# A change to a kernel

A Trainium2 kernel in Tile. Each change is traced through the code before it is run; then its result is given, and at the end why.

## The inputs

From the reference program:

~~~python
D_MODEL = 1024
BATCH = 1
SEQ = 512
DEPTH = 1
DEC_BATCH = 8
DEC_SEQ = 16
PAST_LEN = 256
CHUNK = 64
N_MEM = 256
NORM_EPS = 1e-6
Q_BLOCK = 128
GM_CHUNK = 128
GM_GROUPS = 8
GM_GROUP_DIM = D_MODEL // GM_GROUPS
D_GM = GM_GROUPS * GM_GROUP_DIM
MLA_HEADS = 8
Q_LORA = 384
KV_LORA = 256
NOPE_DIM = 128
ROPE_DIM = 64
V_DIM = 128
D_MLA = MLA_HEADS * V_DIM
ROPE_THETA = 10000.0
MLA_SCALE = (NOPE_DIM + ROPE_DIM) ** -0.5
MEM_HEADS = 4
MEM_HEAD_DIM = 256
D_MEM = MEM_HEADS * MEM_HEAD_DIM
MEM_SCALE = MEM_HEAD_DIM ** -0.5
N_BRANCH = 3
D_FF = -(-(8 * D_MODEL) // (3 * 256)) * 256
IN_SIZES = (D_GM, D_GM, Q_LORA, KV_LORA, ROPE_DIM, D_MEM, D_MODEL, D_MODEL, D_MODEL)
IN_SPLITS = tuple(np.cumsum(IN_SIZES)[:-1].tolist())
D_IN = sum(IN_SIZES)
kernel_name = 'hybrid_gmlp_mla_memory_stream_step'
_drawn_inputs = setup_inputs
def setup_inputs(seed: int = 0) -> dict:
    key = jax.random.key(seed)
    ks = iter(jax.random.split(key, 32))
    nrm = lambda shape, scale: jax.random.normal(next(ks), shape, jnp.float32) * scale
    gain = lambda shape: 1.0 + 0.01 * jax.random.normal(next(ks), shape, jnp.float32)
    L = DEPTH
    return {
        'x_prompt': nrm((BATCH, SEQ, D_MODEL), 1.0),
        'x_sample': nrm((DEC_BATCH, DEC_SEQ, D_MODEL), 1.0),
        'cache_mla_ckv': nrm((L, DEC_BATCH, PAST_LEN, KV_LORA), 1.0),
        'cache_mla_krope': nrm((L, DEC_BATCH, PAST_LEN, ROPE_DIM), 1.0),
        'cache_mem_k': nrm((L, DEC_BATCH, N_MEM, MEM_HEADS, MEM_HEAD_DIM), 1.0),
        'cache_mem_v': nrm((L, DEC_BATCH, N_MEM, MEM_HEADS, MEM_HEAD_DIM), 1.0),
        'mem_prompt': nrm((BATCH, N_MEM, D_MODEL), 1.0),
        'norm_mix_g': gain((L, D_MODEL)),
        'w_in': nrm((L, D_MODEL, D_IN), D_MODEL ** -0.5),
        'gm_norm_g': gain((L, D_GM)),
        'gm_ws': nrm((L, GM_GROUPS, GM_CHUNK, GM_CHUNK), GM_CHUNK ** -0.5),
        'gm_bs': nrm((L, GM_GROUPS, GM_CHUNK), 0.1),
        'mla_q_norm_g': gain((L, Q_LORA)),
        'mla_w_uq': nrm((L, Q_LORA, MLA_HEADS, NOPE_DIM + ROPE_DIM), Q_LORA ** -0.5),
        'mla_kv_norm_g': gain((L, KV_LORA)),
        'mla_w_uk': nrm((L, KV_LORA, MLA_HEADS, NOPE_DIM), KV_LORA ** -0.5),
        'mla_w_uv': nrm((L, KV_LORA, MLA_HEADS, V_DIM), KV_LORA ** -0.5),
        'mem_norm_g': gain((L, D_MODEL)),
        'mem_w_kv': nrm((L, D_MODEL, 2 * D_MEM), D_MODEL ** -0.5),
        'w_br_gm': nrm((L, D_GM, D_MODEL), D_GM ** -0.5),
        'w_br_mla': nrm((L, D_MLA, D_MODEL), D_MLA ** -0.5),
        'w_br_mem': nrm((L, D_MEM, D_MODEL), D_MEM ** -0.5),
        'w_out': nrm((L, D_MODEL, D_MODEL), D_MODEL ** -0.5),
        'norm_ffn_g': gain((L, D_MODEL)),
        'ffn_w_gate': nrm((L, D_MODEL, D_FF), D_MODEL ** -0.5),
        'ffn_w_up': nrm((L, D_MODEL, D_FF), D_MODEL ** -0.5),
        'ffn_w_down': nrm((L, D_FF, D_MODEL), D_FF ** -0.5),
        'final_norm_g': gain((D_MODEL,)),
    }
def setup_inputs(seed=0):
    import zlib
    import numpy as np
    out = dict(_drawn_inputs(seed))
    spreads = {}
    factors = {'norm_mix_g': 5.583,
     'gm_norm_g': 5.7,
     'mla_q_norm_g': 8.0,
     'mla_kv_norm_g': 5.836,
     'mem_norm_g': 5.735,
     'norm_ffn_g': 7.951,
     'final_norm_g': 6.235}
    for name, (base, spread) in spreads.items():
        noise = np.random.default_rng([zlib.crc32(name.encode()), seed]).standard_normal(out[name].shape)
        drawn = base * np.exp(spread * noise) if base else spread * noise
        out[name] = __import__('jax').numpy.asarray(drawn.astype(out[name].dtype))
    for name, factor in factors.items():
        out[name] = (out[name] * factor).astype(out[name].dtype)
    return out
~~~

## The kernel

This version passes the check below. Parts that the changes do not touch are left out, as marked.

~~~python
from contextlib import ExitStack
import numpy as np
import concourse.bacc as bacc
import concourse.bass as bass
import concourse.tile as tile
from concourse import mybir
from concourse.bass_utils import run_bass_kernel_spmd
F32 = mybir.dt.float32
F32R = mybir.dt.float32r
BF16 = mybir.dt.bfloat16
AF = mybir.ActivationFunctionType
ALU = mybir.AluOpType
AX = mybir.AxisListType
PSUM = bass.MemoryType.PSUM
T = 640
TP = 512
TS = 128
HN = 320
EPS = 1e-6
MLA_SCALE = 192 ** -0.5
MEM_SCALE = 1.0 / 16.0
GELU_C = float(np.sqrt(2.0 / np.pi))
DFF = 2816
# ... lines 24 to 39 stand in the diff
        self.tc, self.nc, self.a = tc, tc.nc, a
        self.pin = False
        self.pre = []
    def mm(self, out, l, r, start, stop):
        i = self.nc.tensor.matmul(out, lhsT=l, rhs=r, start=start, stop=stop)
        if self.pin:
            self.tc.keep_in_program_order(i)
    def tr(self, out, in_):
        with self.tc.high_priority(offset=TRPRIO):
            i = self.nc.tensor.transpose(out=out, in_=in_, identity=self.ident)
            if self.pin:
                self.tc.keep_in_program_order(i)
    def dma(self, out, in_):
        self.nc.sync.dma_start(out=out, in_=in_)
    def sub(self, out, a, b):
        self.nc.vector.tensor_tensor(out, a, b, op=ALU.subtract)
    def split(self, h, l, src, scale=None):
        if scale is None:
            self.nc.scalar.copy(h, src)
            self.sub(l, src, h.bitcast(F32))
        else:
            self.nc.scalar.activation(h, src, AF.Copy, scale=scale)
            self.nc.vector.scalar_tensor_tensor(l, src, scale, h.bitcast(F32), op0=ALU.mult, op1=ALU.subtract)
    def wload(self, ap, n):
        with self.tc.high_priority(offset=WPRIO):
            raw = self.wraw(ap, n)
            h, l = self.wsplit()
            self.split(h[:, :n], l[:, :n], raw[:, :n])
        return h, l
    def wsplit(self):
        self.wn = (self.wn + 1) % 3 if self.wx is not None else 0
        pool, bufs = (self.wx, 1) if self.wn == 2 else (self.wp, self.WB)
        return (pool.tile([128, 1024], F32R, tag="wh", bufs=bufs, name="wh"),
                pool.tile([128, 1024], F32R, tag="wl", bufs=bufs, name="wl"))
    def wraw(self, ap, n):
        raw = self.wp.tile([128, 1024], F32, tag="wr", bufs=self.WR, name="wr")
        self.dma(raw[:, :n], ap)
        return raw
    def psb(self):
        return self.pp.tile([128, 2, 512], F32, tag="b", bufs=self.PB["b"], name="psb")
    def psc(self):
        return self.pp.tile([128, 512], F32, tag="sc", bufs=self.PB["sc"], name="psc")
    def ptr(self):
        return self.pp.tile([128, 512], F32, tag="tr", bufs=self.PB["tr"], name="ptr")
    def ppv(self):
        if "pv" not in self.PB:
            return self.psc()
        return self.pp.tile([128, 512], F32, tag="pv", bufs=self.PB["pv"], name="ppv")
    def tmp(self):
        return self.tp.tile([128, T], F32, tag="tmp", bufs=4, name="tmp")
    def sm(self, n, tag):
        return self.tp.tile([128, n], F32, tag=tag, bufs=6, name=tag)
    def halves(self, t):
        return t.rearrange("p (a n) -> p a n", a=2)
    def lin(self, ps, w, xs, k0=0, kn=None, first=True, last=True):
        wh, wl = w
        kn = len(xs) if kn is None else kn
        for k in range(kn):
            xh, xl = xs[k0 + k]
            for i, (lw, rx) in enumerate(((wl, xh), (wh, xh), (wh, xl))):
                for s in range(2):
                    self.mm(ps[:, s, :HN], lw[:, 128 * k:128 * k + 128], rx[:, HN * s:HN * s + HN],
                            first and k == 0 and i == 0, last and k == kn - 1 and i == 2)
    def mm3(self, out, lh, ll, rh, rl, start, stop):
        self.mm(out, ll, rh, start, False)
        self.mm(out, lh, rh, False, False)
        self.mm(out, lh, rl, False, stop)
    def rstd_from(self, st, n, rows=128, scale=1.0):
# ... lines 108 to 113 left out
    def token_rstd(self, s, widths, D):
        st = self.ptr()
        o = 0
        for c, w in enumerate(widths):
            self.mm(st[:w, c:c + 1], s[:, o:o + w], self.ones[:, 0:1], True, True)
            o += w
        return self.rstd_from(st[:, :len(widths)], len(widths), scale=1.0 / D)
# ... lines 121 to 131 left out
    def softmax(self, ps, P, n, scale, norm=True):
        nc = self.nc
        nb = self.sm(1, "nb")
        nc.vector.reduce_max(nb, ps, axis=AX.X, negate=True)
        if scale != 1.0:
            nb2 = self.sm(1, "nb2")
            nc.vector.tensor_scalar(nb2, nb, scale, None, op0=ALU.mult)
            nb = nb2
        se = self.sm(1, "se")
        nc.scalar.activation(P, ps, AF.Exp, bias=nb, scale=scale, accum_out=se)
        rr = self.sm(1, "rr")
        nc.vector.reciprocal(rr, se)
        if norm:
            nc.vector.tensor_scalar(P, P, rr, None, op0=ALU.mult)
        return rr
    def scaled(self, out, ps):
        self.nc.vector.tensor_tensor(self.halves(out), ps[:, :, :HN], self.halves(self.rbc), op=ALU.mult)
    def g(self, i):
        return self.gvec[:, i:i + 1]
    def psum(self, **banks):
        if self.pp is not None:
            self.pp.release()
        self.PB = banks
        self.pp = self.tc.alloc_tile_pool(name="ps", bufs=1, space=PSUM, reuse_waits="tile")
# ... lines 156 to 161 left out
        self.wx, self.wn = None, 0
        cp = pool("const")
        self.wp = pool("wts")
        self.tp = pool("tmps")
        self.ap = pool("acc")
        self.pp = None
        self.psum(sc=6, tr=1, pv=1)
# ... lines 169 to 214 left out
    def mem_kv(self, x1, kv):
# ... lines 216 to 220 left out
        self.wx, self.wn = mp, 2
        w0 = self.wsplit()
        raw = self.wp.tile([128, 1024], F32, tag="wr", bufs=self.WR, name="wr")
# ... lines 224 to 234 left out
        ws = [w0]
# ... lines 236 to 245 left out
            out.append([kv.tile([128, 2, 256], F32R, name=f"{n}{h}") for n in ("kh", "kl", "vh", "vl")])
        self.xs = []
# ... lines 248 to 263 left out
        for m in range(8):
# ... lines 265 to 269 left out
            wait.append((m, ps))
# ... lines 271 to 284 left out
        for q in range(4):
            ps = [self.psc(), self.psc()]
            for kc in range(2):
                w = self.wload(a["w_kvv"][q][:, 1024 * kc:1024 * kc + 1024], 1024)
                for c in range(2):
                    for k in range(4):
                        wsl = slice(256 * k, 256 * k + 256)
                        cs = slice(128 * c, 128 * c + 128)
                        kk = 4 * kc + k
                        self.mm3(ps[c][:, :256], mh[:, kk, cs], ml[:, kk, cs], w[0][:, wsl], w[1][:, wsl], kk == 0, kk == 7)
            vr = self.tmp()
            for c in range(2):
                cs = slice(256 * c, 256 * c + 256)
# ... lines 298 to 309 left out
    def fill(self, n):
        for _ in range(n):
            if not self.line:
                return
            if not next(self.line[0], False):
                self.line.pop(0)
    def block(self, ap, done, nxt):
        w, ps = self.wnext, self.psb()
        if nxt is not None:
            raw, self.wnext = self.wraw(nxt, 1024), self.wsplit()
        for k in range(8):
            ws = slice(128 * k, 128 * k + 128)
            self.lin(ps, (w[0][:, ws], w[1][:, ws]), self.xs, k0=k, kn=1, first=k == 0, last=k == 7)
            if nxt is not None and k in WSTEP:
                ws = slice(256 * WSTEP.index(k), 256 * WSTEP.index(k) + 256)
                self.split(self.wnext[0][:, ws], self.wnext[1][:, ws], raw[:, ws])
            if k < 7:
                yield True
        done(ps)
    def mem_attn(self, kv, Kt):
# ... lines 330 to 335 stand in the diff
        nc.gpsimd.memset(qpad.bitcast(F32), 0.0)
        nc.gpsimd.memset(ppad.bitcast(F32), 0.0)
        self.dma(fold, a["fold"])
        self.omem = [self.ap.tile([128, T], F32, tag="acc", bufs=8, name="omem") for _ in range(8)]
        qs_ = {}
        def slot(pad, k, part):
            return pad[:, k, :].rearrange("p (g b s) -> p g b s", g=2, s=144)[:, :, :, 64 * part:64 * part + 16]
        def into(pad, k, src):
# ... lines 344 to 346 left out
        def q_done(h, d, ps):
            if d == 0:
                qs_[h] = (sp.tile([128, 2, 512], F32R, tag="qh", bufs=1, name="qh"),
                          sp.tile([128, 2, 512], F32R, tag="ql", bufs=1, name="ql"))
            q = self.tmp()
            nc.vector.tensor_tensor(q[:, TP:], ps[:, 1, TP - HN:HN], self.rbc[:, TP:], op=ALU.mult)
            into(qpad, d, q[:, TP:])
            def prompt():
                nc.vector.tensor_tensor(q[:, :HN], ps[:, 0, :HN], self.rbc[:, :HN], op=ALU.mult)
# ... lines 356 to 361 stand in the diff
                f()
            later.clear()
        def cache(src, scale=None):
            raw = sp.tile([128, 512], F32, tag="cr", bufs=4, name="cr")
            self.dma(raw.rearrange("p (k n) -> p k n", k=2), src)
            ch = sp.tile([128, 512], F32R, tag="ch", bufs=CB, name="ch")
            cl = sp.tile([128, 512], F32R, tag="cl", bufs=CB, name="cl")
            self.split(ch, cl, raw, scale)
            return ch, cl
        def windows(out, pad, src, fills, scale=None):
# ... lines 372 to 378 stand in the diff
                    w = pad[:, d, 576 * g + 128 * b:576 * g + 128 * b + 128]
                    cs = slice(256 * d, 256 * d + 256)
                    self.mm(out[:, 256 * g:256 * g + 256], w, ch[:, cs], b == 0 and d == 0, False)
                    self.mm(out[:, 256 * g:256 * g + 256], w, cl[:, cs], False, b == 3 and d == 1)
        def scores(h, i):
            kh, kl = Kt[h][:2]
            qh, ql = qs_[h]
            sc = self.psc()
# ... lines 387 to 389 left out
            P = sp.tile([128, 256], F32, tag="P", bufs=5, name="P")
            self.softmax(sc[:, :256], P, 256, 1.0)
            return P
        def flip(Ps):
            tr = self.ptr()
# ... lines 395 to 397 left out
            pth = sp.tile([128, 512], F32R, tag="pth", bufs=2, name="pth")
            ptl = sp.tile([128, 512], F32R, tag="ptl", bufs=2, name="ptl")
            self.split(pth, ptl, tr)
            return pth, ptl
        def values(h, qp, pt):
            vh, vl = Kt[h][2:]
            for d in range(2):
                pv = self.psc()
                for j in range(2):
                    ds_, js = slice(128 * d, 128 * d + 128), slice(256 * j, 256 * j + 256)
                    self.mm3(pv[:, :256], vh[:, j, ds_], vl[:, j, ds_], pt[0][:, js], pt[1][:, js], j == 0, j == 1)
                nc.scalar.copy(self.omem[2 * h + d][:, 256 * qp:256 * qp + 256], pv[:, :256])
        def out_sample(h, O):
            so = sp.tile([128, 2, 256], F32, tag="so", bufs=2, name="so")
            nc.scalar.copy(so.rearrange("p g n -> p (g n)"), O)
            def finish():
                tr = self.psc()
                for d in range(2):
                    for g in range(2):
                        self.mm(tr[:, 128 * d:128 * d + 128], so[:, g, 128 * d:128 * d + 128], fold[:, g, :], g == 0, g == 1)
                for d in range(2):
# ... lines 419 to 439 stand in the diff
            Ps = [scores(h, i) for i in range(2)]
            e = self.psc()
            for g in range(2):
                self.mm(e[:, :256], fold[:, g, :], so[:, g, :], g == 0, g == 1)
# ... lines 444 to 466 stand in the diff
    def split_o(self, raws, ob):
        out = []
        for r in raws:
            h = ob.tile([128, T], F32R, tag="o", bufs=16, name="oh")
            l = ob.tile([128, T], F32R, tag="o", bufs=16, name="ol")
            self.split(h, l, r)
            out.append((h, l))
        return out
    def merge(self, m, pg, z, first):
        nc = self.nc
        th = self.tmp()
        self.scaled(th, pg)
        nc.scalar.activation(th, th, AF.Tanh, scale=0.5)
        if first:
            self.acc[m] = self.ap.tile([128, T], F32, tag="acc", bufs=8, name="acc")
            nc.vector.scalar_tensor_tensor(self.halves(self.acc[m]), self.halves(th), 1.0, z, op0=ALU.add, op1=ALU.mult)
# ... lines 483 to 496 stand in the diff
            po = self.psb()
            self.lin(po, w, os_)
            self.merge(m, pg, po[:, :, :HN], first)
            for f in hooks.get(2 * m + 1, ()):
                f()
    def mla_consts(self, s2):
# ... lines 503 to 509 left out
        self.qabs = s2.tile([128, 2, 8, 8, 16], F32, name="qabs")
        self.qrs = s2.tile([128, 8, 8, 16], F32, name="qrs")
        self.krh = s2.tile([128, 2, TP], F32R, name="krh")
        self.krl = s2.tile([128, 2, TP], F32R, name="krl")
        for t in (self.qrs, self.krh.bitcast(F32), self.krl.bitcast(F32)):
            self.nc.gpsimd.memset(t, 0.0)
        self.dma(self.Ct, a["rope_c"])
        self.dma(self.St, a["rope_s"])
        self.dma(self.perm, a["perm"])
    def proj(self, tp, names):
# ... lines 520 to 535 stand in the diff
            if k == 0:
                nc.scalar.activation(s, r, AF.Square)
            else:
# ... lines 539 to 545 stand in the diff
        for k, r in enumerate(raws):
            nc.vector.scalar_tensor_tensor(r, r, self.g(gi + k), bc, op0=ALU.mult, op1=ALU.mult)
            self.split(*sp[k], r[:, :TP])
            nc.vector.tensor_copy(smp[:, k, :], r[:, TP:])
        return sp, smp
    def mem_branch(self, s2, ob):
        a = self.a
        tp = self.pool("s2t")
        self.mla_consts(s2)
        st = {}
# ... lines 556 to 578 stand in the diff
        for s in range(2):
            self.mm(pr[s][:, :HN], self.perm, kr[:, HN * s:HN * s + HN], True, True)
        rt = self.tmp()
        self.rope(rt[:, :HN], kr[:, :HN], pr[0][:, :HN], self.Ct[:, :HN], self.St[:, :HN])
        self.rope(rt[:, HN:TP], kr[:, HN:TP], pr[1][:, :TP - HN], self.Ct[:, HN:TP], self.St[:, HN:TP])
        v3 = lambda t: t.rearrange("p (b j) -> p b j", j=16)
        self.rope(v3(rt[:, TP:]), v3(kr[:, TP:]), v3(pr[1][:, TP - HN:HN]), *self.cs_sample())
        self.dma(a["krT_o"], rt[0:64, :])
# ... lines 587 to 595 left out
        nc.vector.tensor_tensor(out, perm, S, op=ALU.mult)
        nc.gpsimd.tensor_tensor(raw, raw, C, op=ALU.mult)
        nc.vector.tensor_tensor(out, out, raw, op=ALU.add)
    def sample_qn(self, s2, pr):
        nc, a = self.nc, self.a
        wn = self.wraw(a["w_uqn"][pr], 768)
        wk = self.wraw(a["w_ukT"][pr], 512)
        ps = self.psb()
        for hh in range(2):
# ... lines 605 to 608 left out
        for hh in range(2):
# ... lines 610 to 613 left out
    def sample_qr(self, pr):
# ... lines 615 to 620 left out
        qr = self.tmp()
# ... lines 622 to 626 left out
        for hh in range(2):
            rs = slice(64 * hh, 64 * hh + 64)
            nc.vector.tensor_copy(self.qrs[rs, :, 2 * pr + hh, :], v3(t[rs, :TS]))
    def sample_b(self, s4, b):
        nc, a = self.nc, self.a
        qabs, qrs = self.qabs, self.qrs
        ckf = s4.tile([128, 2, 272], F32, tag="ckf", bufs=2, name="ckf")
        krf = s4.tile([128, 272], F32, tag="krf", bufs=2, name="krf")
        ctm = s4.tile([128, 2, 256], F32, tag="ctm", bufs=2, name="ctm")
        bs = slice(16 * b, 16 * b + 16)
        self.dma(ckf[:, :, :256], a["ckvT"][b])
        self.dma(krf[:, :256], a["krT"][b])
# ... lines 639 to 645 stand in the diff
        nc.vector.tensor_copy(ntm, tn[:16, :256])
        sc = self.psc()
        for c in range(2):
            self.mm(sc[:, :272], qabs[:, c, b], ckf[:, c, :], c == 0, False)
# ... lines 650 to 718 stand in the diff
        self.rope(rt[:, :TP], qr[:, :TP], pm, self.Ct, self.St)
# ... lines 720 to 761 stand in the diff
            sc = self.psc()
# ... lines 763 to 773 stand in the diff
            else:
# ... lines 775 to 787 stand in the diff
        nc.vector.tensor_scalar(q, q, 0.044715, 1.0, op0=ALU.mult, op1=ALU.add)
        nc.vector.tensor_tensor(q, q, x, op=ALU.mult)
        nc.scalar.activation(q, q, AF.Tanh, scale=GELU_C)
        nc.vector.scalar_tensor_tensor(out, q, 1.0, x, op0=ALU.add, op1=ALU.mult)
    def gmlp(self, x2, r8, ob):
        nc, a = self.nc, self.a
        self.psum(b=3, sc=2)
        os_ = self.split_o(self.o, ob)
        self.xs = []
        for k in range(8):
# ... lines 798 to 813 stand in the diff
        wt = gp.tile([128, 8, 128], F32, name="wt")
        bd = gp.tile([128, 8, 128], F32, name="bd")
        self.dma(gg, a["gm_g"])
        self.dma(bs, a["gm_b"])
        self.dma(wt, a["gm_w"])
        self.dma(bd, a["gm_bd"])
        for t in (wt, bd):
            nc.gpsimd.affine_select(out=t, in_=t, pattern=[[0, 8], [1, 128]], compare_op=ALU.is_ge, fill=0.0,
                                    base=0, channel_multiplier=-1)
        def v_act(t, half):
            vs = vt[t][:, 512 * half:512 * half + 512]
            j = self.tmp()[:, :512]
            self.gelu2(vs, vs, j)
            nc.scalar.activation(j, vs, AF.Square, accum_out=ms[:, t, half:half + 1])
        vt = [gp.tile([128, 1024], F32, name=f"v{t}") for t in range(5)]
        ms = gp.tile([128, 5, 2], F32, name="msv")
        for q in range(4):
            pa, pb, pc = self.psb(), self.psb(), self.psc()
            pss = [pa[:, 0, :256], pa[:, 1, :256], pb[:, 0, :256], pb[:, 1, :256], pc[:, :256]]
            for kc in range(2):
                w = self.wload(a["w_v"][q][:, 1024 * kc:1024 * kc + 1024], 1024)
                for t in range(5):
                    ts_ = slice(128 * t, 128 * t + 128)
                    for k in range(4):
                        ws = slice(256 * k, 256 * k + 256)
                        kk = 4 * kc + k
# ... lines 840 to 846 left out
        us, og = [], []
        def u_block(m):
            w = self.wload(a["w_u"][m], 1024)
            ps = self.psb()
            self.lin(ps, w, self.xs)
            u = r8.tile([128, T], F32, tag="r", bufs=8, name="u")
            self.scaled(u, ps)
# ... lines 854 to 868 stand in the diff
        u_block(0)
        for t in range(3):
            v_act(t, 1)
        u_block(1)
        for t in range(3, 5):
            v_act(t, 1)
        ssum = self.sm(8, "ssum")
        nc.vector.tensor_reduce(ssum[:, :5], ms, axis=AX.X, op=ALU.add)
        r = self.rstd_from(ssum[:, :5], 5, scale=0.25 / 1024)
        rh = self.sm(8, "rh")
        nc.vector.tensor_scalar(rh[:, :5], r[:, :5], 0.5, None, op0=ALU.mult)
        for m in range(2, 8):
# ... lines 881 to 896 stand in the diff
        nc, a = self.nc, self.a
        ms = self.split_o(self.acc, ob)
        hs, s = [], self.rbc
        for m in range(8):
            w = self.wload(a["w_o"][m], 1024)
            ps = self.psb()
            self.lin(ps, w, ms)
            x = self.tmp()
# ... lines 905 to 916 left out
        fp = self.pool("ffn")
        self.wx, self.wn = fp, 2
        rb2 = self.halves(self.rbc)
        aps = []
        slots = [(self.ap, "acc", 8)] * 8 + [(ob, "o", 16)] * 16 + [(fp, "a", 20)] * 20
        for m in range(NF):
# ... lines 923 to 933 stand in the diff
            th = self.tmp()
            nc.scalar.activation(th, gs, AF.Tanh, scale=0.5)
            nc.vector.scalar_tensor_tensor(gs, th, 1.0, gs, op0=ALU.add, op1=ALU.mult)
            nc.gpsimd.tensor_tensor(gs, gs, self.rbc, op=ALU.mult)
            nc.vector.tensor_tensor(self.halves(gs), pu[:, :, :HN], self.halves(gs), op=ALU.mult)
            hl = []
            for _ in range(2):
                p, tg, bf = slots.pop(0)
                hl.append(p.tile([128, T], F32R, tag=tg, bufs=bf, name="a"))
# ... lines 943 to 946 left out
        for o, wdt in ((0, 384), (384, 256)):
# ... lines 948 to 953 left out
            for m in range(8):
# ... lines 955 to 957 left out
                for c0, cn in ((0, 8), (8, 8), (16, 6)):
                    w = self.wload(a["w_fd"][m][:, 128 * c0:128 * (c0 + cn)], 128 * cn)
                    for kk in range(cn):
                        ws = slice(128 * kk, 128 * kk + 128)
# ... lines 962 to 1003 left out
    wu, wv, wcq, wckv, wkr, wqm, ga, gb, gc = np.split(w_in, np.cumsum([1024, 1024, 384, 256, 64, 1024, 1024, 1024]), axis=1)
# ... lines 1005 to 1012 left out
    ws = i["gm_ws"][0]
    bd = np.zeros((128, 8, 128), np.float32)
# ... lines 1015 to 1022 left out
    ckv, kro = i["cache_mla_ckv"][0], i["cache_mla_krope"][0]
# ... lines 1024 to 1063 left out
    aps = {k: nc.dram_tensor("in_" + k, v.shape, F32, kind="ExternalInput").ap() for k, v in d.items()}
    for k, s in _OUT.items():
        aps[k] = nc.dram_tensor("out_" + k, s, F32, kind="ExternalOutput").ap()
# ... lines 1067 to 1071 left out
    ck = np.ascontiguousarray(r["ckvT_o"].T)
# ... lines 1073 to 1079 left out
~~~

## The check

Each version is built for the chip and then run in the instruction-level simulator with its race detector on. The run must end, and the outputs must be finite and agree with the reference within bounds. A version can fail by a data race, a semaphore race, a deadlock, NaN or inf, wrong values, a read of memory that it has not written, or a refusal by the build. The simulator fills memory that was never written with NaN and refuses most reads of bytes that still belong to an earlier tile. Tile gives a tile its slot at its first write; tiles of one tag take their slots in the order in which the code first writes them, while other ready work may be reordered; a deadlock over slots is found when the kernel is built. The race detector takes semaphore waits and drains, with what follows from them, as order. Queue order serves between TensorE's matmuls and transposes, except in the row-tile case below; on another engine it does not order a compute instruction's write after an earlier compute instruction's read, whatever the distance. It also counts as data races, when nothing orders them, two engines on one PSUM bank and 32-partition quadrant, reads included; two matmuls from different row tiles of one tiling mode into one bank and quadrant; and two Pool instructions in which different Q7 cores both read or both write the same 16 partitions, the cores being counted from each operand's start partition. A wait on an engine's compute instruction covers its earlier compute instructions. Most reads of SBUF or PSUM bytes last written under another tensor's name are refused, padding included.

## Change 1, to the kernel above

~~~diff
--- before.py
+++ after.py
@@ -24,16 +24,24 @@
 NF = DFF // 128
 WPRIO = 0
 TRPRIO = 0
-PLAN = (0, 1, 1, 1, 1, 2, 1, 1)
-FA = (1, 1, 1, 1, 1, 1, 1, 0)
-FM = (2, 1, 1, 1)
-FP = (1, 0, 1, 0, 1, 0, 1, 0)
-F0 = 0
-CB = 4
+ORDER = ('S00 S01 S02 S03 h h h S10 T00 T01 S11 T02 S12 h S13 T03 V00 h h T10 h h h T11 h h T12 h h T13 h h V10',
+         'S00 S01 S02 S03 h h h s T00 T01 S10 S11 s S13 T02 h S12 T03 h h V00 h s T10 s h h T11 h h s T12 h h T13 h h V10 s',
+         'S00 S01 S02 h S03 h s T01 s h s s T00 S10 S11 T02 h s S12 S13 T03 h h h s V00 s T10 h h h T11 h T12 s h T13 h h V10 h',
+         'S00 S01 s S03 S02 s s T03 T00 T01 s s S10 S11 T02 S13 s s V00 s s S12 T10 s T11 T13 s T12 s s s s s V10')
+SC3, TR3 = 5, 2
+LAGB = 0
+HOOKS = lambda rckv, nckv, cq, rcq, ncq: {0: [rckv], 1: [nckv], 2: [cq], 4: [rcq], 5: [ncq]}
+FILLS = ((0, 0, 0, 0, 0, 1, 0, 0, 0, 2, 1, 0, 1, 1, 0, 3, 0, 1, 2, 3, 1),
+         (0, 0, 0, 0, 1, 0, 0, 0, 1, 2, 0, 0, 2, 2, 1, 2, 1, 2, 0, 1, 1),
+         (0, 0, 0, 0, 1, 0, 0, 0, 1, 2, 0, 0, 1, 2, 1, 3, 0, 2, 0, 2, 1),
+         (0, 0, 0, 0, 0, 1, 0, 0, 0, 2, 1, 0, 1, 1, 0, 3, 0, 1, 2, 3, 1))
+CB, CU = 4, 2
+NPRE = 2
+WSTEP = (0, 2, 4, 6)
 MSQ = 2
 MLD = (4, 5, 6, 7)
 CU = 2
-WSTEP = (1, 3, 5, 7)
+WSTEP = (0, 2, 4, 6)
 G_MIX, G_MEM, G_Q, G_KV, G_FFN, G_FIN = 0, 8, 16, 19, 21, 29
 class Builder:
     def __init__(self, tc, a):
@@ -330,6 +338,7 @@
         nc, a = self.nc, self.a
         self.psum(b=2, sc=3, tr=1)
         sp = self.pool("s6")
+        self.t2 = self.pool("pre", "right")
         qpad = sp.tile([128, 2, 1152], F32R, name="qpad")
         ppad = sp.tile([128, 2, 1152], F32R, name="ppad")
         fold = sp.tile([128, 2, 128], F32, name="fold")
@@ -356,6 +365,10 @@
                 nc.vector.tensor_tensor(q[:, HN:TP], ps[:, 1, :TP - HN], self.rbc[:, HN:TP], op=ALU.mult)
                 self.split(qs_[h][0][:, d, :], qs_[h][1][:, d, :], q[:, :TP])
             later.append(prompt)
+        def pre_done(ps):
+            raw = self.tmp() if self.pre else self.t2.tile([128, T], F32, name="raw")
+            self.scaled(raw, ps)
+            self.pre.append(raw)
         later = []
         def catch_up():
             for f in later:
@@ -372,7 +385,7 @@
             for i in range(8):
                 g, b = i // 4, i % 4
                 self.fill(fills[i])
-                if fills is FA and i == CU:
+                if pad is qpad and i == CU:
                     catch_up()
                 ch, cl = cache(src[4 * g + b], scale)
                 for d in range(2):
@@ -419,21 +432,21 @@
                     nc.vector.tensor_copy(self.omem[2 * h + d][:, TP:], tr[:, 128 * d:128 * d + 128])
             return finish
         self.pin = True
-        aps = [a["w_qm"][m] for m in range(8)] + [a["w_kvq"][m] for m in range(2)] + [None]
+        aps = [a["w_qm"][m] for m in range(8)] + [a["w_kvq"][m] for m in range(NPRE)] + [None]
         self.wnext = self.wload(aps[0], 1024)
         self.pre = []
-        done = [lambda ps, m=m: q_done(m // 2, m % 2, ps) for m in range(8)] + [self.pre.append] * 2
-        self.line = [self.block(aps[m], done[m], aps[m + 1]) for m in range(10)]
+        done = [lambda ps, m=m: q_done(m // 2, m % 2, ps) for m in range(8)] + [pre_done] * NPRE
+        self.line = [self.block(aps[m], done[m], aps[m + 1]) for m in range(8 + NPRE)]
         self.fill(3)
         r = self.token_rstd(self.rbc, [128] * 5, 1024)
         nc.vector.tensor_copy(self.rtok[:, :5], r[:, :5])
         self.fill(4)
         self.replicate(r, 5, self.rbc)
-        self.fill(9 + F0)
+        self.fill(9 + FILLS[0][0])
         finish = lambda: None
         for h in range(4):
             S = self.psc()
-            windows(S, qpad, a["ck"][h], FA, MEM_SCALE)
+            windows(S, qpad, a["ck"][h], FILLS[h][1:9], MEM_SCALE)
             so = sp.tile([128, 2, 256], F32, tag="so", bufs=2, name="so")
             nc.scalar.copy(so.rearrange("p g n -> p (g n)"), S)
             finish()
@@ -444,23 +457,24 @@
             P = sp.tile([128, 256], F32, tag="P", bufs=5, name="P")
             self.softmax(e[:, :256], P, 256, 1.0)
             Ps += [scores(h, i) for i in range(2, 4)]
-            self.fill(FM[0])
+            self.fill(FILLS[h][9])
             p0 = flip(Ps[:2])
-            self.fill(FM[1])
+            self.fill(FILLS[h][10])
             tr = self.psc()
             for j in range(2):
                 self.tr(tr[:, 128 * j:128 * j + 128], P[:, 128 * j:128 * j + 128])
             for j in range(2):
                 into(ppad, j, tr[:, 128 * j:128 * j + 128])
-            self.fill(FM[2])
+            self.fill(FILLS[h][11])
             p1 = flip(Ps[2:])
             values(h, 0, p0)
             catch_up()
-            self.fill(FM[3])
+            self.fill(FILLS[h][12])
             values(h, 1, p1)
             O = self.psc()
-            windows(O, ppad, a["cv"][h], FP)
+            windows(O, ppad, a["cv"][h], FILLS[h][13:])
             finish = out_sample(h, O)
+        self.fill(99)
         finish()
         self.pin = False
         sp.release()
@@ -483,14 +497,18 @@
         else:
             nc.vector.scalar_tensor_tensor(self.halves(th), self.halves(th), 1.0, z, op0=ALU.add, op1=ALU.mult)
             nc.gpsimd.tensor_tensor(self.acc[m], self.acc[m], th, op=ALU.add)
-    def branch(self, n, os_, first=False, hooks={}):
+    def gate(self, n, m):
+        w = self.wload(self.a["w_g_" + n][m], 1024)
+        pg = self.psb()
+        self.lin(pg, w, self.xs)
+        return pg
+    def branch(self, n, os_, first=False, hooks={}, pg=None):
         a = self.a
         if first:
             self.acc = [None] * 8
         for m in range(8):
-            w = self.wload(a["w_g_" + n][m], 1024)
-            pg = self.psb()
-            self.lin(pg, w, self.xs)
+            if m or pg is None:
+                pg = self.gate(n, m)
             for f in hooks.get(2 * m, ()):
                 f()
             w = self.wload(a["w_br_" + n][m], 1024)
@@ -520,16 +538,16 @@
         raws = []
         for blk in names:
             if self.pre:
-                ps = self.pre.pop(0)
-            else:
-                w = self.wload(self.a["w_kvq"][blk], 1024)
-                ps = self.psb()
-                self.lin(ps, w, self.xs)
-            raw = tp.tile([128, T], F32, tag="raw", bufs=4, name="raw")
+                raws.append(self.pre.pop(0))
+                continue
+            w = self.wload(self.a["w_kvq"][blk], 1024)
+            ps = self.psb()
+            self.lin(ps, w, self.xs)
+            raw = tp.tile([128, T], F32, tag="raw", bufs=3, name="raw")
             self.scaled(raw, ps)
             raws.append(raw)
         return raws
-    def normed(self, raws, gi, tag):
+    def squared(self, raws):
         nc = self.nc
         s = self.tmp()
         for k, r in enumerate(raws):
@@ -539,7 +557,9 @@
                 q = self.tmp()
                 nc.scalar.activation(q, r, AF.Square)
                 nc.vector.tensor_tensor(s, s, q, op=ALU.add)
-        r5 = self.token_rstd(s, [128] * 5, 128 * len(raws))
+        return self.token_rstd(s, [128] * 5, 128 * len(raws))
+    def normed(self, raws, r5, gi, tag):
+        nc = self.nc
         bc = self.tmp()
         self.replicate(r5, 5, bc)
         sp, smp = self.sp[tag]
@@ -556,23 +576,28 @@
         def ckv():
             st["ckv"] = self.proj(tp, [0, 1])
             st["kr"] = self.proj(tp, [2])[0]
+        def rckv():
+            st["rkv"] = self.squared(st["ckv"])
         def nckv():
-            self.ckvn, self.ckvs = self.normed(st["ckv"], G_KV, "ckv")
+            self.ckvn, self.ckvs = self.normed(st["ckv"], st["rkv"], G_KV, "ckv")
             for k in range(2):
                 self.dma(a["ckvT_o"][128 * k:128 * k + 128, :], st["ckv"][k])
         def cq():
             self.rope_key(st["kr"])
             st["cq"] = self.proj(tp, [3, 4, 5])
+        def rcq():
+            st["rq"] = self.squared(st["cq"])
         def ncq():
-            self.cqn, self.cqs = self.normed(st["cq"], G_Q, "cq")
+            self.cqn, self.cqs = self.normed(st["cq"], st["rq"], G_Q, "cq")
         ckv()
         os_ = self.split_o(self.omem, ob)
-        hooks = {1: [nckv], 2: [cq], 4: [ncq]}
+        hooks = HOOKS(rckv, nckv, cq, rcq, ncq)
         for pr in range(4):
             hooks[7 + 2 * pr] = [lambda pr=pr: self.sample_qn(s2, pr)]
             hooks[8 + 2 * pr] = [lambda pr=pr: self.sample_qr(pr)]
         self.branch("mem", os_, first=True, hooks=hooks)
         tp.release()
+        self.t2.release()
     def rope_key(self, kr):
         nc, a = self.nc, self.a
         pr = [self.psc(), self.psc()]
@@ -639,7 +664,7 @@
         self.dma(ctm, a["ckvM"][b])
         nc.vector.tensor_copy(ckf[:, :, 256:272], self.ckvs[:, :, bs])
         nc.vector.tensor_copy(krf[:, 256:272], self.krs[:, bs])
-        tn = self.ptr()
+        tn = self.psc()
         for c in range(2):
             self.tr(tn[:16, 128 * c:128 * c + 128], self.ckvs[:, c, bs])
         ntm = s4.tile([16, 256], F32, tag="ntm", bufs=2, name="ntm")
@@ -650,69 +675,129 @@
         self.mm(sc[:, :272], qrs[:, b], krf, False, True)
         P = s4.tile([128, 272], F32, tag="P4", bufs=2, name="P4")
         self.softmax(sc[:, :272], P, 272, MLA_SCALE)
-        tr = self.ptr()
+        yield True
+        tr = self.psc()
         for j in range(2):
             self.tr(tr[:, 128 * j:128 * j + 128], P[:, 128 * j:128 * j + 128])
         self.tr(tr[:16, 256:384], P[:, 256:272])
         pt = s4.tile([128, 384], F32, tag="pt4", bufs=2, name="pt4")
         nc.scalar.copy(pt[:, :256], tr[:, :256])
         nc.scalar.copy(pt[:16, 256:384], tr[:16, 256:384])
-        ps = self.psb()
+        yield True
+        ps = self.psc()
         for c in range(2):
             cs = slice(128 * c, 128 * c + 128)
-            self.mm(ps[:, c, :128], ctm[:, 0, cs], pt[:, 0:128], True, False)
-            self.mm(ps[:, c, :128], ctm[:, 1, cs], pt[:, 128:256], False, False)
-            self.mm(ps[:, c, :128], ntm[:, cs], pt[:16, 256:384], False, True)
-        nc.scalar.copy(qabs[:, :, b].rearrange("p c h j -> p c (h j)"), ps[:, :, :128])
+            self.mm(ps[:, cs], ctm[:, 0, cs], pt[:, 0:128], True, False)
+            self.mm(ps[:, cs], ctm[:, 1, cs], pt[:, 128:256], False, False)
+            self.mm(ps[:, cs], ntm[:, cs], pt[:16, 256:384], False, True)
+        nc.scalar.copy(qabs[:, :, b].rearrange("p c h j -> p c (h j)"), ps[:, :256].rearrange("p (c n) -> p c n", c=2))
+    def sample_up(self):
+        for half in range(2):
+            wv = self.wraw(self.a["w_uv4"][half], 1024)
+            for hp in range(2):
+                po = self.psc()
+                for hh in range(2):
+                    for c in range(2):
+                        o = 512 * c + 256 * hp + 128 * hh
+                        self.mm(po[:, 128 * hh:128 * hh + 128].rearrange("p (b j) -> p b j", j=16), wv[:, o:o + 128],
+                                self.qabs[:, c, :, 4 * half + 2 * hp + hh, :], c == 0, c == 1)
+                for hh in range(2):
+                    self.nc.vector.tensor_copy(self.o[4 * half + 2 * hp + hh][:, TP:], po[:, 128 * hh:128 * hh + 128])
+                if half + hp < 2:
+                    yield True
+    def sample_steps(self, s4):
+        for b in range(0, 8, 2):
+            live = [self.sample_b(s4, b), self.sample_b(s4, b + 1)]
+            while live:
+                for g in list(live):
+                    if not next(g, False):
+                        live.remove(g)
+                    yield True
+        yield from self.sample_up()
     def mla(self, s2, r8):
-        nc, a = self.nc, self.a
-        self.psum(b=1, sc=4, tr=1, pv=1)
+        nc = self.nc
+        self.psum(sc=SC3, tr=TR3, pv=1)
         s4 = self.pool("s4", "right")
         s3 = self.pool("s3", "right")
         self.o = [r8.tile([128, T], F32, tag="r", bufs=8, name="omla") for _ in range(8)]
-        todo = [lambda b=b: self.sample_b(s4, b) for b in range(8)] + [self.sample_up]
-        nxt = self.mla_heads(0, s3)
+        self.pt3 = [s3.tile([128, 1664], F32R, name=n) for n in ("pth", "ptl")]
+        for t in self.pt3:
+            nc.gpsimd.memset(t[:, 1408:1536].bitcast(F32), 0.0)
+        self.w3 = self.wload(self.a["w_uqn"][0], 768)
+        nxt = {}
+        for _ in self.mla_heads(0, s3, nxt):
+            pass
+        self.pin = True
+        todo = self.sample_steps(s4)
         for pr in range(4):
-            for hh in range(2):
-                for _ in range(PLAN[2 * pr + hh]):
-                    todo.pop(0)()
-                self.mla_attn(pr, hh, s3, *nxt)
-            if pr < 3:
-                nxt = self.mla_heads(pr + 1, s3)
-        for f in todo:
-            f()
+            now, nxt = nxt, {}
+            heads = self.mla_heads(pr + 1, s3, nxt) if pr < 3 else iter(())
+            st = [self.mla_attn(pr, hh, s3, now) for hh in range(2)]
+            for tok in ORDER[pr].split():
+                if tok == "h":
+                    next(heads, False)
+                elif tok == "s":
+                    next(todo, False)
+                else:
+                    kind, hh, i = tok
+                    st[int(hh)][kind](int(i))
+            for _ in heads:
+                pass
+        for _ in todo:
+            pass
+        self.pin = False
         s3.release()
         s4.release()
-    def sample_up(self):
-        for half in range(2):
-            wv = self.wraw(self.a["w_uv4"][half], 1024)
-            for hh in range(4):
-                h = 4 * half + hh
-                po = self.psc()
-                for c in range(2):
-                    o = 512 * c + 128 * hh
-                    self.mm(po[:, :TS].rearrange("p (b j) -> p b j", j=16), wv[:, o:o + 128], self.qabs[:, c, :, h, :], c == 0, c == 1)
-                self.nc.vector.tensor_copy(self.o[h][:, TP:], po[:, :TS])
-    def mla_heads(self, pr, s3):
+    def pieces(self, ap, n, parts):
+        raw, w = self.wraw(ap, n), self.wsplit()
+        def go():
+            for i in range(parts):
+                cs = slice(n * i // parts, n * (i + 1) // parts)
+                self.split(w[0][:, cs], w[1][:, cs], raw[:, cs])
+                yield True
+        return w, go()
+    def mla_heads(self, pr, s3, out):
         nc, a = self.nc, self.a
-        wn = self.wload(a["w_uqn"][pr], 768)
-        ps = self.psb()
-        q = []
+        wn = self.w3
+        wk, more = self.pieces(a["w_uk"][pr], 896, 4)
+        out["q"], out["k"] = [], []
         for hh in range(2):
+            ps = self.psc()
             for k in range(3):
                 ws = slice(256 * k + 128 * hh, 256 * k + 128 * hh + 128)
-                self.mm3(ps[:, hh, :], wn[0][:, ws], wn[1][:, ws], *self.cqn[k], k == 0, k == 2)
+                self.mm3(ps, wn[0][:, ws], wn[1][:, ws], *self.cqn[k], k == 0, k == 2)
+                next(more, False)
+                if k < 2:
+                    yield True
             qh = s3.tile([128, TP], F32R, tag="qnh", bufs=2, name="qnh")
             ql = s3.tile([128, TP], F32R, tag="qnl", bufs=2, name="qnl")
-            self.split(qh, ql, ps[:, hh, :], MLA_SCALE)
-            q.append((qh, ql))
-        wk = self.wload(a["w_uk"][pr], 896)
+            self.split(qh, ql, ps, MLA_SCALE)
+            out["q"].append((qh, ql))
+            yield True
+        wv, more = self.pieces(a["w_uv"][pr], 512, 2)
         pq = self.psc()
         for k in range(3):
             ws = slice(128 * k, 128 * k + 128)
             self.mm3(pq, wk[0][:, ws], wk[1][:, ws], *self.cqn[k], k == 0, k == 2)
+            if k < 2:
+                next(more, False)
+                yield True
         qr = self.tmp()
         nc.scalar.copy(qr[:, :TP], pq)
+        yield True
+        def keys(hh):
+            ps = self.psc()
+            for c in range(2):
+                ws = slice(384 + 256 * c + 128 * hh, 384 + 256 * c + 128 * hh + 128)
+                self.mm3(ps, wk[0][:, ws], wk[1][:, ws], *self.ckvn[c], c == 0, c == 1)
+                if c < 1:
+                    yield True
+            kh = s3.tile([128, TP], F32R, tag="kh", bufs=2, name="kh")
+            kl = s3.tile([128, TP], F32R, tag="kl", bufs=2, name="kl")
+            self.split(kh, kl, ps)
+            out["k"].append((kh, kl))
+        yield from keys(0)
+        yield True
         pm = self.psc()
         self.mm(pm, self.perm, qr[:, :TP], True, True)
         rt = self.tmp()
@@ -720,42 +805,40 @@
         qrh = s3.tile([128, TP], F32R, tag="qrh", bufs=2, name="qrh")
         qrl = s3.tile([128, TP], F32R, tag="qrl", bufs=2, name="qrl")
         self.split(qrh, qrl, rt[:, :TP], MLA_SCALE)
-        ps = self.psb()
-        kk = []
-        for hh in range(2):
-            for c in range(2):
-                ws = slice(384 + 256 * c + 128 * hh, 384 + 256 * c + 128 * hh + 128)
-                self.mm3(ps[:, hh, :], wk[0][:, ws], wk[1][:, ws], *self.ckvn[c], c == 0, c == 1)
-            kh = s3.tile([128, TP], F32R, tag="kh", bufs=2, name="kh")
-            kl = s3.tile([128, TP], F32R, tag="kl", bufs=2, name="kl")
-            self.split(kh, kl, ps[:, hh, :])
-            kk.append((kh, kl))
-        wv = self.wload(a["w_uv"][pr], 512)
+        out["qr"] = (qrh, qrl)
+        yield True
+        yield from keys(1)
+        yield True
         vv = [(s3.tile([128, 4, 128], F32R, tag="vh", bufs=3, name="vh"),
                s3.tile([128, 4, 128], F32R, tag="vl", bufs=3, name="vl")) for _ in range(2)]
+        out["v"] = vv
+        more = iter(())
+        if pr < 3:
+            self.w3, more = self.pieces(a["w_uqn"][pr + 1], 768, 4)
         for jp in range(2):
-            ps = self.psb()
+            ps = self.psc()
             for jj in range(2):
                 js = slice(256 * jp + 128 * jj, 256 * jp + 128 * jj + 128)
                 for c in range(2):
                     ch, cl = self.ckvn[c]
-                    self.mm3(ps[:, jj, :256], ch[:, js], cl[:, js], wv[0][:, 256 * c:256 * c + 256], wv[1][:, 256 * c:256 * c + 256],
-                             c == 0, c == 1)
+                    self.mm3(ps[:, 256 * jj:256 * jj + 256], ch[:, js], cl[:, js],
+                             wv[0][:, 256 * c:256 * c + 256], wv[1][:, 256 * c:256 * c + 256], c == 0, c == 1)
+                next(more, False)
+                if jj < 1:
+                    yield True
             for hh in range(2):
                 self.split(vv[hh][0][:, 2 * jp:2 * jp + 2, :], vv[hh][1][:, 2 * jp:2 * jp + 2, :],
-                           ps[:, :, 128 * hh:128 * hh + 128])
-        return q, kk, vv, qrh, qrl
-    def mla_attn(self, pr, hh, s3, q, kk, vv, qrh, qrl):
+                           ps.rearrange("p (j n) -> p j n", j=2)[:, :, 128 * hh:128 * hh + 128])
+            if jp < 1:
+                yield True
+    def mla_attn(self, pr, hh, s3, m):
         nc = self.nc
-        h = 2 * pr + hh
-        qh, ql = q[hh]
-        kh, kl = kk[hh]
-        vh, vl = vv[hh]
-        pth = s3.tile([128, 1664], F32R, tag="pth", bufs=1, name="pth")
-        ptl = s3.tile([128, 1664], F32R, tag="ptl", bufs=1, name="ptl")
-        for t in (pth, ptl):
-            nc.gpsimd.memset(t[:, 1408:1536].bitcast(F32), 0.0)
-        for i in range(4):
+        pth, ptl = self.pt3
+        Ps = {}
+        def S(i):
+            qh, ql = m["q"][hh]
+            kh, kl = m["k"][hh]
+            qrh, qrl = m["qr"]
             n = 128 * (i + 1)
             N = max(256, n)
             qs = slice(128 * i, 128 * i + 128)
@@ -763,11 +846,13 @@
             self.mm3(sc[:, :N], qh[:, qs], ql[:, qs], kh[:, :N], kl[:, :N], True, False)
             self.mm3(sc[:, :N], qrh[:, qs], qrl[:, qs], self.krh[:, hh, :N], self.krl[:, hh, :N], False, False)
             self.mm(sc[:, n - 64:n], self.maskl, self.maskr, False, True)
-            P = s3.tile([128, TP], F32, tag="P", bufs=3, name="P")
-            self.softmax(sc[:, :n], P[:, :n], n, 1.0)
+            Ps[i] = s3.tile([128, n], F32, tag=f"P{i}", bufs=1, name="P")
+            self.softmax(sc[:, :n], Ps[i], n, 1.0)
+        def T(i):
+            n = 128 * (i + 1)
             tr = self.ptr()
             for j in range(i + 1):
-                self.tr(tr[:, 128 * j:128 * j + 128], P[:, 128 * j:128 * j + 128])
+                self.tr(tr[:, 128 * j:128 * j + 128], Ps[i][:, 128 * j:128 * j + 128])
             if i < 3:
                 dv = lambda t: t[:, 128 * i:128 * i + 384 * (i + 1)].rearrange("p (j n) -> p j n", n=384)[:, :, :128]
                 self.split(dv(pth), dv(ptl), tr[:, :n].rearrange("p (j n) -> p j n", n=128))
@@ -775,13 +860,16 @@
                 dv = lambda t: t[:, 384:1536].rearrange("p (j n) -> p j n", n=384)[:, :, :128]
                 self.split(dv(pth), dv(ptl), tr[:, :384].rearrange("p (j n) -> p j n", n=128))
                 self.split(pth[:, 1536:1664], ptl[:, 1536:1664], tr[:, 384:512])
-        pv = self.ppv()
-        for j in range(4):
-            i0 = min(j, 2)
-            o = 128 * i0 + 384 * j
-            w = 128 * (4 - i0)
-            self.mm3(pv[:, 128 * i0:], vh[:, j, :], vl[:, j, :], pth[:, o:o + w], ptl[:, o:o + w], j == 0, j == 3)
-        nc.scalar.copy(self.o[h][:, :TP], pv)
+        def V(_):
+            vh, vl = m["v"][hh]
+            pv = self.ppv()
+            for j in range(4):
+                i0 = min(j, 2)
+                o = 128 * i0 + 384 * j
+                w = 128 * (4 - i0)
+                self.mm3(pv[:, 128 * i0:], vh[:, j, :], vl[:, j, :], pth[:, o:o + w], ptl[:, o:o + w], j == 0, j == 3)
+            nc.scalar.copy(self.o[2 * pr + hh][:, :TP], pv)
+        return {"S": S, "T": T, "V": V}
     def gelu2(self, out, x, q):
         nc = self.nc
         nc.scalar.activation(q, x, AF.Square)
@@ -798,16 +886,21 @@
             n = self.tmp()
             self.dma(n, a["xT"][128 * k:128 * k + 128, :])
             self.split_x(x2, n, k)
-        for m in range(8):
+        zs = []
+        def br(m):
             w = self.wload(a["w_br_mla"][m], 1024)
             po = self.psb()
             self.lin(po, w, os_)
             z = r8.tile([128, T], F32, tag="r", bufs=8, name="z")
             nc.scalar.copy(self.halves(z), po[:, :, :HN])
-            w = self.wload(a["w_g_mla"][m], 1024)
-            pg = self.psb()
-            self.lin(pg, w, self.xs)
-            self.merge(m, pg, self.halves(z), False)
+            zs.append(z)
+        for m in range(LAGB):
+            br(m)
+        for m in range(8):
+            if LAGB + m < 8:
+                br(LAGB + m)
+            pg = self.gate("mla", m)
+            self.merge(m, pg, self.halves(zs[m]), False)
         gp = self.pool("gm")
         gg = gp.tile([128, 1024], F32, name="gg")
         bs = gp.tile([128, 8, 128], F32, name="bs")
@@ -854,15 +947,19 @@
             self.gelu2(u, u, self.tmp())
             us.append(u)
         def mix(m):
-            ps = self.psb()
+            if m % 2:
+                ps = [self.psc(), self.psc()]
+            else:
+                ps = self.psb()
+                ps = [ps[:, 0, :], ps[:, 1, :]]
             cs = slice(128 * m, 128 * m + 128)
             for n in range(4):
-                self.mm(ps[:, 0, 128 * n:128 * n + 128], vt[n][:, cs], wt[:, m, :], True, True)
-            self.mm(ps[:, 1, :TS], vt[4][:, cs], bd[:, m, :], True, True)
+                self.mm(ps[0][:, 128 * n:128 * n + 128], vt[n][:, cs], wt[:, m, :], True, True)
+            self.mm(ps[1][:, :TS], vt[4][:, cs], bd[:, m, :], True, True)
             t = self.tmp()
-            nc.vector.tensor_tensor(t[:, :TP].rearrange("p (n q) -> p n q", q=128), ps[:, 0, :].rearrange("p (n q) -> p n q", q=128),
+            nc.vector.tensor_tensor(t[:, :TP].rearrange("p (n q) -> p n q", q=128), ps[0].rearrange("p (n q) -> p n q", q=128),
                                     bs[:, m:m + 1, :].broadcast_to([128, 4, 128]), op=ALU.add)
-            nc.vector.tensor_tensor(t[:, TP:].rearrange("p (n q) -> p n q", q=16), ps[:, 1, :TS].rearrange("p (n q) -> p n q", q=16),
+            nc.vector.tensor_tensor(t[:, TP:].rearrange("p (n q) -> p n q", q=16), ps[1][:, :TS].rearrange("p (n q) -> p n q", q=16),
                                     bs[:, m:m + 1, 0:16].broadcast_to([128, 8, 16]), op=ALU.add)
             nc.vector.scalar_tensor_tensor(us[m], t, 0.5, us[m], op0=ALU.mult, op1=ALU.mult)
             og.extend(self.split_o([us[m]], ob))
@@ -881,16 +978,16 @@
             u_block(m)
             if m < 4:
                 for t in ((0, 1, 2), (3, 4))[m - 2]:
-                    nc.scalar.activation(vt[t], vt[t], AF.Copy, scale=rh[:, t:t + 1])
-                    nc.gpsimd.tensor_tensor(vt[t], vt[t], gg, op=ALU.mult)
+                    nc.gpsimd.scalar_tensor_tensor(vt[t], vt[t], rh[:, t:t + 1], gg, op0=ALU.mult, op1=ALU.mult)
             if m == 4:
                 self.dma(a["gmv_o"], vt[4])
             if m > 4:
                 mix(2 * m - 10)
                 mix(2 * m - 9)
+        pg = self.gate("gm", 0)
         mix(6)
         mix(7)
-        self.branch("gm", og)
+        self.branch("gm", og, pg=pg)
         gp.release()
         self.psum(b=3, tr=1, pv=1)
     def ffn(self, x3, ob):
@@ -923,11 +1020,12 @@
             w = self.wload(a["w_fg"][m], 1024)
             pg = self.psb()
             self.lin(pg, w, hs)
+            if m == 0:
+                r = self.token_rstd(s, [128] * 5, 1024)
             w = self.wload(a["w_fu"][m], 1024)
             pu = self.psb()
             self.lin(pu, w, hs)
             if m == 0:
-                r = self.token_rstd(s, [128] * 5, 1024)
                 self.replicate(r, 5, self.rbc)
             gs = self.tmp()
             nc.vector.tensor_tensor(self.halves(gs), pg[:, :, :HN], rb2, op=ALU.mult)
~~~

### Trace

1. Hunks in order.
   - Constants: `ORDER`, `SC3, TR3 = 5, 2`, `FILLS`, `NPRE`, `WSTEP`.
   - `mem_attn`: right-side pool "pre", `pre_done`, catch-up test by `pad is qpad`, new fill counts.
   - `gate` is factored out of `branch`.
   - `proj` takes finished SBUF raws, and tag "raw" drops from 4 to 3 slots. `normed` is split into `squared` and `normed`.
   - `sample_b` becomes a generator on `sc` banks. `sample_up` and `sample_steps` are generators.
   - `mla` interleaves heads, attention and samples. `pt3` is shared, and P has tags P0..P3 with one slot each.
   - `gmlp`: `br`, `mix` on `sc` for odd m, Pool `scalar_tensor_tensor`, early gate. `ffn`: earlier `token_rstd`.

2. Fill counts. A block needs 8 `next` calls: 7 yields, then the end. The first fills are 3+4+9+0 = 16, so blocks 0 and 1 finish. Rows 0 to 3 of `FILLS` each sum to 16, so ten blocks take exactly 80 calls and `fill(99)` finds an empty line. Each row has 21 entries: 0, 1:9, 9..12, 13:21.

3. Can `q_done` overwrite `qpad` while the current head still needs it? In row 0 the sum through index 12 is 5, and the eighth call comes at index 15, inside `windows(O, ppad, ...)`. Row 1 reaches 8 at index 13, row 2 at 14, row 3 at 15. All lie after `windows(S, qpad, ...)`. The second block ends at index 20, before the next head. `prompt` runs at i == 2 of the next qpad window, before `scores`, and after the old `qh` was last read.

4. Pre raws. Block 8 writes the t2 tile; block 9 finds `self.pre` non-empty and takes a `tmp` slot, held until `nckv`. Can four tmp slots run out? The `later` queue was cleared at i == 2 of head 3, so no q tile is held by then. `squared` adds s and q, making three. After that merge's th is short-lived and `normed` adds bc. The hidden body of `replicate` may add one, but s has by then been read by `token_rstd`. Four are not exceeded by the printed lines.

5. Tag "raw" has 3 slots. kr takes one; `cq` runs `self.rope_key(st["kr"])` before projecting [3, 4, 5], so kr is released ahead of the third raw's need. r5 is a small tile with six slots, used one hook later: 0→1 and 4→5. Hooks 7 and up do not collide with these.

6. Pool order for "pre". It opens on the right in `mem_attn` and is released at the end of `mem_branch`. Whether another right-side pool is opened or closed between these lies in lines 169 to 214, left out. This stays an unseen risk. `s3` and `s4` open later and close within `mla`.

7. PSUM in `mla`: 5+2+1 = 8 banks. Does anything there still call `psb`, whose key "b" is gone? `sample_b`, `sample_up`, `mla_heads` and `mla_attn` print only `psc`, `ptr`, `ppv`. `sample_qn`, which uses `psb`, runs from the mem branch hooks.

8. Steps of `mla_heads`: q0 written at 3, q1 at 6, qr copy at 9, kh0 at 11, qrh at 12, kh1 at 14, first v at 16, end at 18. Tags qnh and kh have two slots, so q0' needs S00..S03 before it, and q1' needs S10..S13.
   - ORDER[0]: third h after S03; h 5 and 6 after S13. The row has 15 h, so v comes after V10.
   - ORDER[1]: third h after S03; h 6 after S12, the last of that head's S.
   - ORDER[2]: third h after S03; h 5 and 6 after S13.
   V00 precedes step 16 in every row, so with three v slots the second v' has its slot. No heads run at pr 3.

9. P tags with one slot: ORDER[0] puts S10 before T00, and ORDER[1] puts S13 before T03. Is that a slot cycle? S10's matmuls write an `sc` bank; only its exp waits for P0. T00's transposes follow on TensorE and read the earlier P0 through their own `Ps` dict. They need only a `tr` bank, so T00 runs and frees P0. For S13: T02, h 4, S12's matmuls and T03 lie in pinned order, needing at most S13, S12 and the head's bank of five. S12's exp may queue behind S13's `se`, but T03 does not need S12's exp. The pin is only in `mm` and `tr`, so ScalarE work is free to move. No cycle follows.

10. `pt3`. Columns written: T0 at 0; T1 at 128, 512; T2 at 256, 640, 1024; T3 at 384, 768, 1152, 1536. V reads 0:512, 512:896, 1024:1280, 1408:1664. The last includes zeros from the memset of 1408:1536, which no T writes. All are covered. V00 precedes T10 in every row, and V10 precedes the next pair's T, so values are not mixed. T03 before T00 in ORDER[3] touches disjoint columns.

11. Weight pieces. wk has 4 parts, pulled at hh0 k0..2 and hh1 k0, before `pq`. wv has 2 parts, pulled at k0 and k1. The next w3 has 4 parts over the four jp/jj. Live pairs at most two: w3+wk, wk+wv, wv+w3'. `WB` is not printed, but `block` already holds w and wnext together.

12. Samples. Each generator has 3 steps, so 24 for four pairs, plus 4 for `sample_up`. ORDER gives 6+7+16 = 29 s tokens; the surplus meets `next(todo, False)`. Two samples are live, matching the bufs=2 tags. `ps[:, cs]`: the c=0 group closes before c=1's start clears the bank's bits, and the Trainium skill's page "PSUM — Partial Sum Buffer" says bits are cleared, not data. The same holds for `po` and the jj halves; interleaved heads use other banks.

13. `gmlp`: b=3 takes 6 banks and sc=2 the rest. `mix` of odd m takes two `sc`; even m takes one `psb`; the held gate `pg` leaves two `psb`. `ps[1][:, :TS]` is written before it is read. The Pool op `scalar_tensor_tensor(vt[t], vt[t], rh[:, t:t + 1], gg, ...)` has only SBUF operands, all fp32, same start partition, so the PSUM ban does not apply. Whether Pool accepts this form the Trainium skill does not say. The arithmetic equals the two removed ops. `rh` comes from VectorE under tracked dependencies.

14. `ffn`: `token_rstd` takes the `tr` bank, r stays in a small tile, and `replicate` writes `rbc` before gs reads it. `s = self.rbc` is read by `token_rstd` before that write, in code order.

15. Weighing. No printed line gives a fault. The riskiest new access is S10's exp into P0 before T00, closed by T00's transposes not depending on it. Left over are the right-side pool nesting, the Pool instruction's legality, and SBUF space, whose total cannot be formed. The forecast is a pass, with a build refusal as the main alternative.

Verdict before the run: it passes the check (chance of passing: 80 in 100).

### Result

The version was refused by the build.

~~~text
ValueError: I-7832: Engine Pool is invalid for TensorScalarPtr instruction. Must be DVE. A scalar_tensor_tensor runs only on the Vector engine (DVE), and the compiler refuses the program. Use nc.vector.scalar_tensor_tensor
  line 1166, in kernel: Builder(tc, aps).build()
  line 209, in build: self.gmlp(x2, r8, ob)
  line 981, in gmlp: nc.gpsimd.scalar_tensor_tensor(vt[t], vt[t], rh[:, t:t + 1], gg, op0=ALU.mult, op1=ALU.mult)
~~~

## Trying a fix

The message refuses an instruction for its engine: `scalar_tensor_tensor` runs only on the Vector engine, and line 981 in `gmlp` issues it through `nc.gpsimd`. Change 1 wrote that line. It replaced a ScalarE `activation` with `scale=rh[:, t:t + 1]` and a Pool `tensor_tensor` with `gg` by one fused Pool instruction. The loop reaches it first at m == 2 with t == 0. Step 13 weighed the operands' memory and dtype and left the engine's support open. A repair has to multiply each `vt[t]` by its column of `rh` and by `gg` on an engine that accepts the instruction. Naming `nc.vector` keeps the single fused operation, where restoring the two old lines would undo it. Every other printed `scalar_tensor_tensor` uses `nc.vector`; the other printed Pool calls are `memset`, `tensor_tensor` and `affine_select`.

~~~diff
--- before.py
+++ after.py
@@ -979,5 +979,5 @@
             if m < 4:
                 for t in ((0, 1, 2), (3, 4))[m - 2]:
-                    nc.gpsimd.scalar_tensor_tensor(vt[t], vt[t], rh[:, t:t + 1], gg, op0=ALU.mult, op1=ALU.mult)
+                    nc.vector.scalar_tensor_tensor(vt[t], vt[t], rh[:, t:t + 1], gg, op0=ALU.mult, op1=ALU.mult)
             if m == 4:
                 self.dma(a["gmv_o"], vt[4])
~~~

The Vector engine accepts this form, and the operands, their values and the tiles stay the same, so this refusal goes. Input and output of `vt[t]` coincide exactly, and Tile orders the new reader and writer. No space is added. The refusal came while `gmlp` was being traced, so a slot deadlock in `mla`, a race or wrong values could still be hidden. The recounted slots and banks speak against that, and a pass is the likelier end. Chance of passing: 82 in 100.

The patched version passed the check.

The run confirms that `nc.vector` is accepted for this instruction and that the whole patched version passes; it was not run on a chip. The patch cures the fault for the check and adds no order beyond what the data need. It gives up only the use of Pool for this step, and keeps the fused operation. No other printed line needs mending.

## Why change 1 failed

What decides the case is the pairing of engine and instruction: a `scalar_tensor_tensor` belongs to the Vector engine, so no shape, slot or order matters. The rule comes from the message. Before the change, the scale by `rh` was a ScalarE `activation` and the multiply by `gg` a Pool `tensor_tensor`, so Pool never had the per-partition scale.

On a chip. The build refuses this version, so no program exists and nothing reaches a chip.

The trace in hindsight. Step 13 went wrong. It checked that the operands were fp32 in SBUF with one start partition, left open whether Pool accepts the form, and moved on. Step 15 listed the instruction's legality among what was left over and still forecast a pass at 80. Its sentence "No printed line gives a fault" is false: the added `nc.gpsimd.scalar_tensor_tensor` line is printed and is the one refused.

The printed code gave a warning, though not the rule itself: `split`, `merge`, `gelu2` and `mix` all issue their `scalar_tensor_tensor` on `nc.vector`. Step 15 ranked this new pairing below the S10 and T00 order, which step 9 had closed.

Step 12 also miscounts the tokens. `ORDER` holds 6, 8 and 16 "s" tokens in its last three rows, 30 in all and not 29. `sample_steps` has 27 yields, so 28 `next` calls run it to its end, as the step says. The two surplus tokens meet `next(todo, False)`, and the closing `for _ in todo` finds the generator finished. The conclusion is unaffected, and the patched version, which leaves these lines alone, passed.

To carry over. When a change fuses two instructions or moves one to another engine, check that this engine accepts that kind of instruction as well as the operands' memory and dtype; `scalar_tensor_tensor` is refused on Pool and must be on the Vector engine.
